# A change to a kernel

A Trainium2 kernel in raw Bass. Each change is traced through the code before it is run; then its result is given, and at the end why.

## The inputs

From the reference program:

~~~python
D_MODEL = 1024
BATCH = 1
SEQ = 256
DEPTH = 1
GDN_HEADS = 4
GDN_DK = 128
GDN_DV = 128
ML_HEADS = 4
ML_DK = 128
ML_DV = 128
CONV_WIDTH = 4
CHUNK = 64
GATE_SOFTCAP = 15.0
N_EXPERTS = 32
TOP_K = 4
D_EXPERT = 1024
SWIGLU_LIMIT = 7.0
SWIGLU_ALPHA = 1.702
EXPERT_BLOCK = 256
NORM_EPS = 1e-6
GDN_QK = GDN_HEADS * GDN_DK
GDN_V = GDN_HEADS * GDN_DV
ML_QK = ML_HEADS * ML_DK
ML_V = ML_HEADS * ML_DV
IN_WIDTHS = (GDN_QK, GDN_QK, GDN_V, GDN_V, GDN_HEADS, GDN_HEADS,
             ML_QK, ML_QK, ML_V, ML_V, ML_HEADS, ML_HEADS,
             D_MODEL, D_MODEL)
D_IN = sum(IN_WIDTHS)
SPLIT_POINTS = [int(s) for s in np.cumsum(IN_WIDTHS)[:-1]]
kernel_name = "hybrid_gdn_mlstm_moe_block"
~~~

The reference program's inputs, by name, type and shape:

~~~text
x: float32 [1, 256, 1024]
norm_mix: float32 [1, 1024]
w_in: float32 [1, 1024, 6160]
gdn_conv: float32 [1, 4, 1536]
gdn_a_log: float32 [1, 4]
gdn_dt_bias: float32 [1, 4]
gdn_norm: float32 [1, 128]
ml_conv: float32 [1, 4, 1024]
ml_b_i: float32 [1, 4]
ml_b_f: float32 [1, 4]
ml_norm: float32 [1, 512]
w_up_gdn: float32 [1, 512, 1024]
w_up_ml: float32 [1, 512, 1024]
w_out: float32 [1, 1024, 1024]
norm_ffn: float32 [1, 1024]
w_router: float32 [1, 1024, 32]
b_router: float32 [1, 32]
w_gate_up: float32 [1, 32, 1024, 2048]
b_gate_up: float32 [1, 32, 2048]
w_down: float32 [1, 32, 1024, 1024]
b_down: float32 [1, 32, 1024]
norm_final: float32 [1024]
~~~

## The kernel

This version passes the check below. Parts that the changes do not touch are left out, as marked.

~~~python
from contextlib import ExitStack
import concourse.bass as bass
from concourse import mybir
F32 = mybir.dt.float32
I32 = mybir.dt.int32
U32 = mybir.dt.uint32
BF16 = mybir.dt.bfloat16
ALU = mybir.AluOpType
ACT = mybir.ActivationFunctionType
AX = mybir.AxisListType
P = 128
GATE_SOFTCAP = 15.0
# ... lines 13 to 16 left out
HALF = 512
SLOTS = 64
RING = 8
DOUBLES = 10
MIXER_PLACES = 4
PIECE = 2048
TAPS = 4
def decoder_layer(nc, x, norm_mix, w_in, gdn_conv, gdn_a_log, gdn_dt_bias, gdn_norm, ml_conv,
                  ml_b_i, ml_b_f, ml_norm, w_up_gdn, w_up_ml, w_out, norm_ffn, w_router,
                  b_router, w_gate_up, b_gate_up, w_down, b_down, norm_final, out):
    _, S, D = x.shape
    E = w_router.shape[2]
    FE = w_down.shape[2]
    H = gdn_a_log.shape[1]
    DH = gdn_norm.shape[1]
    T = S // P
    KC = D // P
    HC = H * DH // P
# ... lines 35 to 56 left out
    PW = PIECE // KC
# ... lines 58 to 62 left out
    OUT_FIRST = UP_FIRST + 4
    MOE_FIRST = OUT_FIRST + 4
    GU, DN = 0, 1
    doubles, released = [], []
    def weights_of(g):
        return GROUPS[g][:1] if g == SHARED else GROUPS[g]
    def fetch_down(g):
        doubles.extend((DN, col, side) for side in range(2) for col in weights_of(g))
    for g in range(N_GROUPS):
        a, b = GROUPS[g]
        doubles.extend((GU, a, i) for i in range(KC // 2))
        if g != SHARED:
            released.extend((GU, a, i) for i in range(KC // 2))
        if g > 0:
            fetch_down(g - 1)
            released.extend((DN, col, side) for side in range(2) for col in weights_of(g - 1))
        if g != SHARED:
            doubles.extend((GU, b, i) for i in range(KC // 2))
# ... lines 81 to 83 left out
    doubles.extend((GU, LONE, i) for i in range(KC // 2))
    released.extend((GU, LONE, i) for i in range(KC // 2))
    fetch_down(N_GROUPS - 1)
    released.extend((DN, col, side) for side in range(2) for col in weights_of(N_GROUPS - 1))
    doubles.extend((DN, LONE, side) for side in range(2))
    released.extend((DN, LONE, side) for side in range(2))
    release_of = {d: i for i, d in enumerate(released)}
    assert len(set(doubles)) == len(release_of) == 6 * E
    with ExitStack() as ctx:
        def sb(name, shape, dt=F32):
            return ctx.enter_context(nc.sbuf_tensor(name, shape, dt))
        sems = {}
        def sem(name):
            if name not in sems:
                sems[name] = ctx.enter_context(nc.semaphore(name))
            return sems[name]
        ring = sb("ring", [P, DOUBLES, 2 * PIECE])
# ... lines 101 to 104 left out
        def mixer_only(n):
            at_early[0] += n
            assert at_early[0] <= 2 * PIECE
# ... lines 108 to 110 left out
        xs = sb("xs", [P, T, D])
        hn = sb("hn", [P, T, D])
# ... lines 113 to 130 left out
        om = hn[:, 0, :].rearrange("p (t c) -> p t c", t=T)
        og = hn[:, 1, :].rearrange("p (t c) -> p t c", t=T)
        scal_rows = ltm[0:4 * H, 0, :, :].rearrange("p t i -> p (t i)")
        scr = cvm[:, 2 * HC - 2:2 * HC, :].rearrange("p a s -> p (a s)")
        ident = sb("ident", [P, P])
# ... lines 136 to 148 left out
        fnorm = sb("fnorm", [P, D])
# ... lines 150 to 168 left out
        ss = sb("ss", [P, 2 * H])
        rstd = sb("rstd", [P, 2 * H])
# ... lines 171 to 190 left out
        picked = sb("picked", [3 * E, 2, SLOTS], BF16)
        load8 = sb("load8", [P, E])
        top8 = sb("top8", [P, 8])
        top8i = sb("top8i", [P, 8], U32)
        heavy = sb("heavy", [P, 1])
        shift27 = sb("shift27", [P, 1])
        of_last = sb("of_last", [P, T])
        at_heavy = sb("at_heavy", [P, E])
        moved = sb("moved", [P, T, E])
        of_heavy = sb("of_heavy", [P, T])
        ids = sb("ids", [1, XCOLS], I32)
        ecol = sb("ecol", [P, 1])
        rankT = cvm[0:E, 2 * HC - 2, :]
        eq = dead_k[:, S:S + T * TOP_K * E].rearrange("p (t j e) -> p t j e", t=T, j=TOP_K)
        at_prm = [0]
        def by_expert(n):
            at_prm[0] += n
            return prm[0:E, at_prm[0] - n:at_prm[0]]
        again, order, cntc, heavy_col = by_expert(MORE), by_expert(MORE), by_expert(1), by_expert(1)
# ... lines 210 to 219 stand in the diff
        xT = cvg[:, 0:4, :].rearrange("p a (b s) -> p (a b) s", b=2)
        act = cvg[:, 4:8, :].rearrange("p (e a) s -> p e (a s)", e=2)
        actT = cvg[:, 8:12, :].rearrange("p (e a) s -> p e (a s)", e=2)
        glu_g = cvm[:, 0:2, :].rearrange("p a s -> p (a s)")
        glu_u = cvm[:, 2:4, :].rearrange("p a s -> p (a s)")
        glu_s = cvm[:, 4:6, :].rearrange("p a s -> p (a s)")
        scat_left = onehot
        actT_left = act[:, 1, :]
        ysb = vb[:, :, :, :].rearrange("p h t i -> p (h t i)")
        bdn = ysb[0:E, :]
        logitsT = dead_k[0:E, 0:S]
        x2T = cvg[:, 0:KC, :]
        def landed(eng, j):
# ... lines 233 to 238 stand in the diff
            place_at[d], turn_at[d] = s, turns[s]
            turns[s] += 1
        def full(place):
# ... lines 242 to 247 stand in the diff
        def here(eng, d):
            name, before = full(place_at[d])
            eng.wait_ge(sem(name), 16 * (before + turn_at[d] + 1))
        def done_with(eng, d):
            eng.wait_ge(sem("double_done"), release_of[d] + 1)
        def gate_up_done(eng, g, e):
            if g == SHARED and e == 0:
                eng.wait_ge(sem("shared_first_done"), 1)
            else:
                done_with(eng, (GU, LONE if g == N_GROUPS else weights_of(g)[min(e, len(weights_of(g)) - 1)], KC // 2 - 1))
        def down_done(eng, g):
            done_with(eng, (DN, weights_of(g)[-1], 1))
        def left_count(eng):
            return eng.value_load(n_left[0:1, 0:1], min_val=0, max_val=EXTRA)
        w_in_v = w_in.rearrange("l (k p) c -> p (l k) c", p=P)
        up_v = [w.rearrange("l (k p) c -> p (l k) c", p=P) for w in (w_up_ml, w_up_gdn)]
        out_v = w_out.rearrange("l (k p) c -> p (l k) c", p=P)
        gu_v = w_gate_up.rearrange("l e (i p j) c -> (l e) p i (j c)", p=P, j=2)
        dn_v = w_down.rearrange("l e (m p j) c -> (l e) p m (j c)", p=P, j=4)
        def by_block(place, k):
            return place.rearrange("p (k c) -> p k c", k=k)
        def slot3(s, k):
            return by_block(ring[:, s // 2, (s % 2) * PIECE:(s % 2 + 1) * PIECE], k)
        block = ctx.enter_context(nc.Block())
        @block.sync
        def _(sp):
            for t in range(T):
                sp.dma_start(xs[:, t, :], x.rearrange("b (t p) d -> p (b t) d", p=P)[:, t, :]).then_inc(sem(f"x{t}_loaded"), 16)
            at = 0
            for src, name in ((gdn_conv, "l w (c p) -> (l w c) p"), (ml_conv, "l w (c p) -> (l w c) p"),
                              (norm_mix, "l (c p) -> (l c) p"), (norm_ffn, "l (c p) -> (l c) p")):
                v = src.rearrange(name, p=P)
                sp.dma_start(prm[at:at + v.shape[0], :], v).then_inc(sem("prm_loaded"), 16)
                at += v.shape[0]
            for dst, src in ((sbias[:, 0:H], gdn_dt_bias), (sbias[:, 2 * H:3 * H], ml_b_i), (sbias[:, 3 * H:4 * H], ml_b_f),
                            (alog[:, :], gdn_a_log)):
                sp.dma_start(dst, src.rearrange("l c -> (l c)").partition_broadcast(P)).then_inc(sem("sbias_loaded"), 16)
            def put(s, src, k):
                sp.dma_start(slot3(s, k), src).then_inc(sem(f"w_full{s}"), 16)
            def fetch(i, e):
                kind, col, part = doubles[i]
                src = (gu_v, dn_v)[kind][bass.ds(e, 1), :, part, :].rearrange("e p c -> p e c")
                sp.dma_start(by_block(double(doubles[i]), 1), src).then_inc(sem(full(place_at[doubles[i]])[0]), 16)
            def fixed(col):
                return STAND_IN + 1 + col
            for j in range(MOE_FIRST):
                if j >= RING:
                    sp.wait_ge(sem("piece_done"), j - RING + 1)
                if j < N_IN:
                    put(j % RING, w_in_v[:, :, in_cols[j]:in_cols[j] + PW], KC)
                elif j < OUT_FIRST:
                    i = j - UP_FIRST
                    put(j % RING, up_v[i // 2][:, :, (i % 2) * HALF:(i % 2 + 1) * HALF], HC)
                else:
                    i = j - OUT_FIRST
                    put(j % RING, out_v[:, 2 * i:2 * i + 2, :], 2)
                if j == RING:
                    fetch(0, fixed(0))
            for i in range(1, DOUBLES):
                s = ring_order[i]
                if s == 5:
                    sp.wait_ge(sem("piece_done"), N_IN - 1)
                elif s == 8:
                    sp.wait_ge(sem("piece_done"), N_IN)
                elif s == 9:
                    sp.wait_ge(sem("piece_done"), MOE_FIRST)
                elif s in (6, 7):
                    sp.wait_ge(sem("og_ready"), T)
                else:
                    sp.wait_ge(sem("piece_done"), UP_FIRST + 2 * s + 2)
# ... lines 318 to 324 stand in the diff
                        sp.wait_ge(sem("items_ready"), 1)
# ... lines 326 to 331 stand in the diff
                    one = sp.value_load(ids[0:1, bass.ds(LEFT + n, 1)], min_val=0, max_val=E - 1)
                    sp.wait_ge(sem("sums_done"), n * T + T)
                    for i in range(6):
                        src = gu_v[bass.ds(one, 1), :, i, :] if i < 4 else dn_v[bass.ds(one, 1), :, i - 4, :]
                        sp.dma_start(by_block(ring[:, i, :], 1),
                                     src.rearrange("e p c -> p e c")).then_inc(sem(full(i)[0]), 16)
            for t in range(T):
                sp.wait_ge(sem("result_ready"), t + 1)
                sp.dma_start(out.rearrange("b (t p) d -> p (b t) d", p=P)[:, t, :], hn[:, t, :]).then_inc(sem("stored"), 16)
            sp.wait_ge(sem("stored"), 16 * T)
        @block.gpsimd
        def _(pool):
            n = [0]
            def link(ins):
                n[0] += 1
                ins.then_inc(sem("pool_step"), 1)
                pool.wait_ge(sem("pool_step"), n[0])
            link(pool.memset(ident[:, :], 0.0))
            pool.affine_select(out=ident[:, :], in_=ident[:, :], compare_op=ALU.not_equal, fill=1.0, base=0,
                               pattern=[[-1, P]], channel_multiplier=1).then_inc(sem("ident_ready"), 1)
# ... lines 352 to 382 left out
            for i in range(3):
                own = slice(i * E, (i + 1) * E)
# ... lines 385 to 391 left out
        assert MOE_FIRST % RING == 0
        @block.tensor
        def _(pe):
            def proj(j):
# ... lines 396 to 401 left out
                w = slot3(j % RING, KC)
# ... lines 403 to 410 left out
            def transposes(src, banks, signal):
                for i, s in enumerate(src):
                    mm = pe.transpose(B[banks[i // 4]][:, (i % 4) * P:(i % 4 + 1) * P], s, ident[:, :])
                    if i % 4 == 3 or i == len(src) - 1:
# ... lines 415 to 429 left out
            def keep_busy(n, at=7):
                for i in range(n):
                    pe.matmul(B[at][:, 0:P], ident[:, :], ident[:, :], start=True, stop=True)
            keep_busy(12)
            pe.wait_ge(sem("prm_loaded"), 64)
            pe.transpose(B[4][:, 0:96], prm[:, :], ident[0:96, 0:96]).then_inc(sem("prm_turned"), 1)
            keep_busy(8)
            for t in range(T):
                pe.wait_ge(sem("hn_ready"), t + 1)
                transposes([hn[:, t, k * P:(k + 1) * P] for k in range(KC)], [2 * t, 2 * t + 1], "h_turned")
# ... lines 440 to 445 left out
            for t in range(T):
                mm = pe.transpose(B[5][:, t * 4 * H:(t + 1) * 4 * H], scal_rows[:, t * P:(t + 1) * P], ident[0:4 * H, 0:4 * H])
# ... lines 448 to 453 left out
            pe.matmul(B[5][:, 64 + 2 * H:64 + 4 * H], triu[:, :], g8[:, 1, :], start=True, stop=False,
                      skip_group_check=True)
            pe.matmul(B[5][:, 64 + 3 * H:64 + 4 * H], ones[:, :], g8[:, 0, H:2 * H], start=False, stop=True,
                      skip_group_check=True)
            pe.matmul(B[5][:, 96:96 + H], ones[:, :], g8[:, 0, 0:H], start=True, stop=True,
                      skip_group_check=True).then_inc(sem("cum_done"), 1)
            proj(2)
            pe.wait_ge(sem("row_source_ready"), 1)
            for t in range(T):
                pe.transpose(B[5][0:2 * H, 128 + t * P:128 + (t + 1) * P], rowsrc[:, t, :], ident[:, :])
            for t in range(T):
                mm = pe.transpose(B[4][0:H, 128 + t * P:128 + (t + 1) * P], acol[:, t, :], ident[:, :])
# ... lines 466 to 473 left out
            for t in range(T):
                mm = pe.transpose(B[5][:, 480 + t * H:480 + (t + 1) * H], cmrow[:, t * P:(t + 1) * P], ident[0:H, 0:H])
            mm.then_inc(sem("runmax_turned"), 1)
            def spread(src, first, banks, signal):
                n = src.shape[0]
                for h in range(H):
                    mm = pe.matmul(B[banks[h // 2]][:, (h % 2) * S:(h % 2 + 1) * S],
                                   ident[0:n, first + h:first + h + 1].to_broadcast([n, P]), src[:, :],
# ... lines 482 to 508 left out
            def level_t1(m):
                pe.wait_ge(sem("level_ready"), m + 1)
                per_head((0, 1), "t1_done",
                         lambda h, t: (ltm[:, h, t, :], ident[:, :] if m == 0 else inv[:, h, t, :]))
# ... lines 513 to 581 left out
            def lift(i):
# ... lines 583 to 588 left out
                src = cvm[:, 0:HC, :]
                w = slot3(j % RING, HC)
                for c in range(4):
                    for k in range(HC):
                        mm = pe.matmul(B[6 + c // 2][:, (c % 2) * S:(c % 2 + 1) * S], w[:, k, c * P:(c + 1) * P],
                                       src[:, k, :], start=(k == 0), stop=(k == HC - 1))
                mm.then_inc(sem("piece_done"), 1)
            def lift_chunk(i, t, banks):
                landed(pe, UP_FIRST + 2 + i)
                w = slot3((UP_FIRST + 2 + i) % RING, HC)
                for c in range(4):
                    for k in range(HC):
                        at = (c % 2) * S + t * P
                        mm = pe.matmul(B[banks[c // 2]][:, at:at + P], w[:, k, c * P:(c + 1) * P],
# ... lines 603 to 626 left out
            def out_product(i, k, t, n):
                kk = 2 * i + k
                return pe.matmul(B[2 * t + n], gate_g[:, kk, t * P:(t + 1) * P],
                                 slot3((OUT_FIRST + i) % RING, 2)[:, k, n * HALF:(n + 1) * HALF],
# ... lines 631 to 645 left out
            for t in range(T):
                pe.wait_ge(sem("x2_ready"), t + 1)
                transposes([xs[:, t, k * P:(k + 1) * P] for k in range(KC)], [4 + 2 * t, 5 + 2 * t], "x2_turned")
# ... lines 649 to 656 left out
            for t in range(T):
                mm = pe.transpose(B[1][:, t * E:(t + 1) * E], logitsT[:, t * P:(t + 1) * P], ident[0:E, 0:E])
            mm.then_inc(sem("logits_done"), 1)
            def gather(n, b):
                for k in range(KC // 2 * b, KC // 2 * (b + 1)):
                    for t in range(T):
                        by_row = hn[:, t, :].rearrange("s (i p j) -> s i j p", p=P, j=2)
# ... lines 664 to 666 left out
            def open_gate_up(n, e):
# ... lines 668 to 670 left out
                for half in range(2):
                    for side in range(2):
                        at = side * FE + half * HALF
                        pe.matmul(B[4 + half][side * SLOTS:(side + 1) * SLOTS, :], picked[:, e, :], bgu[:, at:at + HALF],
                                  start=True, stop=False, skip_group_check=True)
            def gate_up_row(k, e, w, after=None):
                for half in range(2):
                    for side in range(2):
                        at = side * FE + half * HALF
                        mm = pe.matmul(B[4 + half][side * SLOTS:(side + 1) * SLOTS, :], xT[:, k, e * SLOTS:(e + 1) * SLOTS],
                                       w[:, (k % 2) * PIECE + at:(k % 2) * PIECE + at + HALF], start=False,
                                       stop=(k == KC - 1), skip_group_check=True)
                return mm
            def gate_up(n, e):
# ... lines 685 to 687 left out
                    pe.wait_ge(sem("xT_ready"), n * 2 + 2)
                elif e == 1:
                    pe.wait_ge(sem("xT_ready"), 2)
                if e == 1:
                    open_gate_up(n, 1)
                for i in range(KC // 2):
                    if n == 0 and e == 0 and i % 2 == 0:
                        pe.wait_ge(sem("xT_ready"), i // 2 + 1)
                    d = (GU, col, i)
                    here(pe, d)
                    for k in (2 * i, 2 * i + 1):
                        mm = gate_up_row(k, e, double(d))
                    if not keeps:
                        mm.then_inc(sem("double_done"), 1)
                    elif i == KC // 2 - 1:
                        mm.then_inc(sem("shared_first_done"), 1)
            def down(n, sides=(0, 1)):
                if sides[0] == 0:
                    pe.wait_ge(sem("turned_copied"), n * 2 + 2)
# ... lines 707 to 715 stand in the diff
                                mm = pe.matmul(B[6 + half][e * SLOTS:(e + 1) * SLOTS, :], actT[:, e, at:at + SLOTS],
                                               by_block(double(of[e]), 4)[:, j, half * HALF:(half + 1) * HALF],
                                               start=(side == 0 and j == 0), stop=(side == 1 and j == 3),
# ... lines 719 to 726 stand in the diff
                                       by_block(w, 4)[:, j, half * HALF:(half + 1) * HALF],
                                       start=(side == 0 and j == 0), stop=(side == 1 and j == 3),
                                       skip_group_check=True)
                return mm
            def turn_act(n, e, to):
                pe.wait_ge(sem("act_ready"), n * 2 + (e + 1))
                by_row = act[:, e, :].rearrange("s (p j) -> s j p", j=4)
                for c in range(4):
                    mm = pe.transpose(B[to][:, c * P:(c + 1) * P], by_row[:, c, :], ident[:, :])
                mm.then_inc(sem("act_turned"), 1)
            def turn_weighted(n, to):
                pe.wait_ge(sem("weighted_ready"), n * (2 * T) + 2 * T)
                for t in range(T):
                    mm = pe.transpose(B[to][:, t * P:(t + 1) * P], weighted[:, t, :], ident[:, :])
                mm.then_inc(sem("weighted_turned"), 1)
            def scatter(n):
                pe.wait_ge(sem("y_copied"), n * 2 + 2)
                pe.wait_ge(sem("scat_ready"), n + 1)
                for t in range(T):
                    for half in range(2):
                        mm = pe.matmul(B[2 * t + half], scat[:, t, :], ysb[:, half * HALF:(half + 1) * HALF],
                                       start=False, stop=False, skip_group_check=True)
                mm.then_inc(sem("scattered"), 1)
            def seed_sums():
# ... lines 751 to 753 left out
                for t in range(T):
                    for half in range(2):
                        pe.matmul(B[2 * t + half], gatesT[:, t * P:(t + 1) * P], bdn[:, half * HALF:(half + 1) * HALF],
                                  start=True, stop=False, skip_group_check=True)
# ... lines 758 to 760 left out
            at = T * E
            pe.matmul(B[1][:, at:at + E], striu[:, :], chosen[:, 0, :], start=True, stop=True)
            pe.matmul(B[1][:, at + E:at + 2 * E], striu[:, :], chosen[:, 1, :], start=True, stop=False)
            pe.matmul(B[1][:, at + E:at + 2 * E], ones[:, :], chosen[:, 0, :], start=False,
# ... lines 765 to 771 left out
            for t in range(T):
                pe.transpose(B[0][0:E, t * P:(t + 1) * P], gates[:, t, :], ident[:, :])
            for t in range(T):
                pe.transpose(B[1][0:E, t * P:(t + 1) * P], lg[:, t, :], ident[:, :])
# ... lines 776 to 779 left out
            mm.then_inc(sem("counts_done"), 1)
            gate_up(0, 0)
            pe.wait_ge(sem("again_ready"), 1)
            pe.matmul(B[0][0:E, S + 8:S + 8 + MORE], striu[0:E, 0:E], again[:, :], start=True, stop=True)
            pe.matmul(B[0][:, S + 16:S + 16 + MORE], ones[0:E, :], again[:, :], start=True, stop=True).then_inc(sem("order_done"), 1)
            pe.wait_ge(sem("onehot_ready"), 4 * T)
            gather(1, 1)
            gather(1, 0)
            gate_up(0, 1)
            pe.wait_ge(sem("placed_ready"), 1)
            for t in range(T):
                pe.matmul(B[0][:, 32 + t * EXTRA:32 + (t + 1) * EXTRA], gatesT[:, t * P:(t + 1) * P], placed[:, :],
                          start=True, stop=True)
            for t in range(T):
                pe.matmul(B[0][:, 64 + t * EXTRA:64 + (t + 1) * EXTRA], rankT[:, t * P:(t + 1) * P], placed[:, :],
                          start=True, stop=False)
                pe.matmul(B[0][:, 64 + t * EXTRA:64 + (t + 1) * EXTRA], ones[0:E, :], shift[:, :], start=False, stop=True)
            pe.matmul(B[0][:, 96:96 + EXTRA], ecol[0:E, :].to_broadcast([E, P]), placed[:, :], start=True,
                      stop=True).then_inc(sem("extra_done"), 1)
            turn_act(0, 0, 2)
# ... lines 800 to 810 stand in the diff
                turn_act(n, 0, 6)
                scatter(n - 1)
                pe.wait_ge(sem("onehot_ready"), n * (2 * T) + 4 * T)
                gather(n + 1, 1)
                pe.wait_ge(sem("turned_copied"), n * 2 + 1)
                gather(n + 1, 0)
                pe.wait_ge(sem("xT_ready"), n * 2 + 3)
                turn_act(n, 1, 7)
                pe.wait_ge(sem("xT_ready"), n * 2 + 4)
                turn_weighted(n, 6)
                open_gate_up(n + 1, 0)
            last = N_GROUPS - 1
            gate_up(N_GROUPS, 0)
            pe.wait_ge(sem("scat_ready"), N_GROUPS)
            down(last, (0,))
            turn_act(N_GROUPS, 0, 4)
            turn_weighted(N_GROUPS, 5)
            pe.wait_ge(sem("turned_copied"), N_GROUPS * 2 + 1)
            pe.wait_ge(sem("scat_ready"), N_GROUPS + 1)
            keep_busy(8, 4)
            down(last, (1,))
            def scatter_lone():
                for t in range(T):
                    for half in range(2):
                        own = slice(half * SLOTS, (half + 1) * SLOTS)
                        mm = pe.matmul(B[2 * t + half], scat_left[own, t, :], ysb[own, half * HALF:(half + 1) * HALF],
                                       start=False, stop=True, skip_group_check=True)
# ... lines 838 to 845 stand in the diff
            for mm in scatter_lone():
                mm.then_inc(sem("sums_done"), 1)
            left = left_count(pe)
            with pe.If(left > 0):
                with pe.Fori(0, left) as n:
                    pe.wait_ge(sem("picked_ready"), n + ROUNDS * 2 + 1)
                    for k in range(KC):
                        for t in range(T):
                            by_row = hn[:, t, :].rearrange("s (i p j) -> s i j p", p=P, j=2)
                            pe.matmul(B[6 + k // 4][:, (k % 4) * P:(k % 4 + 1) * P], by_row[:, k // 2, k % 2, :],
                                      onehot[:, t, :], start=(t == 0), stop=(t == T - 1))
                    for t in range(T):
                        mm = pe.transpose(B[5][:, t * P:(t + 1) * P], weighted[:, t, :], ident[:, :])
                    mm.then_inc(sem("weighted_turned"), 1)
                    pe.wait_ge(sem("scat_ready"), n + ROUNDS + 1)
                    for half in range(2):
                        for side in range(2):
                            at = side * FE + half * HALF
                            pe.matmul(B[4 + half][side * SLOTS:(side + 1) * SLOTS, :], picked[:, 0, :], bgu[:, at:at + HALF],
                                      start=True, stop=False, skip_group_check=True)
# ... lines 866 to 869 left out
                    mm.then_inc(sem("double_done"), 1)
                    pe.wait_ge(sem("act_ready"), n + ITEMS + 1)
                    by_row = act[:, 0, :].rearrange("s (p j) -> s j p", j=4)
                    for c in range(4):
                        mm = pe.transpose(B[6][:, c * P:(c + 1) * P], by_row[:, c, :], ident[:, :])
                    mm.then_inc(sem("act_turned"), 1)
                    pe.wait_ge(sem("turned_copied"), n + ITEMS + 1)
                    for side in range(2):
                        left_here(pe, 4 + side, n)
                        mm = down_lone(side, ring[:, 4 + side, :])
                    mm.then_inc(sem("double_done"), 1)
                    pe.wait_ge(sem("y_copied"), n * 2 + ROUNDS * 2 + 2)
                    for mm in scatter_lone():
                        mm.then_inc(sem("sums_done"), 1)
        @block.vector
        def _(dve):
# ... lines 886 to 894 left out
            dve.memset(rstd[:, :], 1.0).then_inc(sem("root_warm"), 1)
            link(dve.memset(sbias[:, H:2 * H], 0.0))
            def mean_square(norm, t):
                dve.wait_ge(sem("x_squared"), norm * T + t + 1)
                dve.tensor_scalar(ss[:, t:t + 1], ss[:, t:t + 1], 1.0 / D, NORM_EPS, ALU.mult,
                                  ALU.add).then_inc(sem("mean_square_ready"), 1)
            def normalised(norm, t, done):
                dve.wait_ge(sem("root_ready"), norm * T + t + 1)
                link(dve.reciprocal(rstd[:, t:t + 1], rstd[:, t:t + 1]))
                dve.tensor_scalar(hn[:, t, :], xs[:, t, :], rstd[:, t:t + 1], None, ALU.mult).then_inc(sem(done), 1)
# ... lines 905 to 928 left out
            def conv(j):
                for c in range(2):
# ... lines 931 to 933 left out
                    elif i < 4 * HC:
# ... lines 935 to 937 left out
                    src = B[6 + j % 2][:, c * S:(c + 1) * S]
                    if c == 0:
                        dve.wait_ge(sem("conv_tap3"), 2 * j + 2)
                    for tap in (2, 1, 0):
                        d = TAPS - 1 - tap
                        w = prmT[:, col + tap * stride:col + tap * stride + 1]
                        ins = dve.scalar_tensor_tensor(out=dst[:, d:], in0=src[:, 0:S - d], scalar=w, in1=dst[:, d:],
# ... lines 945 to 997 left out
            for h in range(H):
                src = B[4 + h // 2][:, (h % 2) * S:(h % 2 + 1) * S]
                link(dve.tensor_scalar(pt[:, h, 0:2, :].rearrange("p b i -> p (b i)"), src, acol[:, 0, h:h + 1], 0.0,
                                       ALU.subtract, ALU.max))
                ins = dve.tensor_scalar(pt[:, h, 2, :], src[:, P:S], acol[:, 1, h:h + 1], 0.0, ALU.subtract, ALU.max)
# ... lines 1003 to 1030 left out
            ib = bc(ident[:, :].unsqueeze(1), [P, H * T, P])
# ... lines 1032 to 1046 left out
            def level_dve(m, between=None):
                for b in range(2):
                    dve.wait_ge(sem("t1_done"), 2 * m + b + 1)
                    ins = dve.tensor_copy(t18[:, b * HALF:(b + 1) * HALF], B[b])
# ... lines 1051 to 1055 left out
                if m < len(LEVELS) - 1:
                    for b in range(2):
                        dve.wait_ge(sem("p_done"), 2 * (m - 1) + b + 1)
                        v = invf[:, b * HALF:(b + 1) * HALF]
                        link(dve.tensor_tensor(v, v, B[2 + b], ALU.add))
                for b in range(2):
                    dve.wait_ge(sem("q_done"), 2 * (m - 1) + b + 1)
                    v = invTf[:, b * HALF:(b + 1) * HALF]
# ... lines 1064 to 1098 left out
            def head_norm(o, scratch, t, col):
                v = o[:, t, :]
                link(dve.tensor_tensor(scratch, v, v, ALU.mult))
                link(dve.tensor_reduce(ss[:, col:col + H], scratch.rearrange("p (h i) -> p h i", h=H), AX.X, ALU.add))
# ... lines 1103 to 1106 left out
            dve.tensor_scalar(ss[:, :], ss[:, :], 1.0 / DH, NORM_EPS, ALU.mult, ALU.add).then_inc(sem("ml_ms_ready"), 1)
# ... lines 1108 to 1110 left out
            def gated(o, t, norm, gate, done, signals):
                v = o[:, t, :]
                v3 = v.rearrange("p (h i) -> p h i", h=H)
                link(dve.tensor_tensor(v3, v3, bc(rstd[:, t * H:(t + 1) * H].unsqueeze(2), [P, H, P]), ALU.mult))
# ... lines 1115 to 1120 left out
            link(dve.reciprocal(rstd[:, :], rstd[:, :]))
# ... lines 1122 to 1137 left out
            def gdn_rows(t):
                head_norm(og, scr, t, t * H)
                v = ss[:, t * H:(t + 1) * H]
                dve.tensor_scalar(v, v, 1.0 / DH, NORM_EPS, ALU.mult, ALU.add).then_inc(sem("gdn_ms_ready"), 1)
                dve.wait_ge(sem("gdn_root"), t + 1)
                v = rstd[:, t * H:(t + 1) * H]
# ... lines 1144 to 1178 left out
            for i in range(2):
                dve.wait_ge(sem("piece_done"), UP_FIRST + 2 + i + 1)
                for b in range(2):
                    at = slice(4 * i + 2 * b, 4 * i + 2 * b + 2)
                    v = gate_g[:, at, :].rearrange("p c s -> p (c s)")
                    link(dve.tensor_tensor(v, v, B[(6, 4)[i] + b], ALU.mult))
                    ins = dve.tensor_tensor(v, v, gate_m[:, at, :].rearrange("p c s -> p (c s)"), ALU.add)
# ... lines 1186 to 1188 left out
            def residual(t, done, wait=None):
                for n in range(2):
                    if wait:
                        wait(2 * t + n)
                    v = xs[:, t, n * HALF:(n + 1) * HALF]
                    ins = dve.tensor_tensor(v, v, B[2 * t + n], ALU.add)
                    if n == 0:
                        link(ins)
                ins.then_inc(sem(done), 1)
            def out_bank(i):
                if i < 2 * T - 1:
                    dve.wait_ge(sem("out_bank_done"), i + 1)
                else:
                    dve.wait_ge(sem("piece_done"), MOE_FIRST)
# ... lines 1203 to 1209 left out
            residual(0, "x2_ready", out_bank)
            mean_square(1, 0)
            residual(1, "x2_ready", out_bank)
# ... lines 1213 to 1237 left out
            def glu(n, e):
# ... lines 1239 to 1241 left out
                both = bank45[:, :, :].rearrange("p b (f two) -> p b f two", two=2)
# ... lines 1243 to 1278 left out
            for t in range(T):
                ins = dve.scalar_tensor_tensor(out=lg[:, t, :], in0=B[1][:, t * E:(t + 1) * E], scalar=rstd[:, t:t + 1],
# ... lines 1281 to 1363 left out
            x3 = lambda at: B[0][:, at:at + T * EXTRA].rearrange("p (t k) -> p t k", t=T)
# ... lines 1365 to 1386 left out
            dve.tensor_copy(ysb[SLOTS:P, HALF:D], B[5][SLOTS:P, :]).then_inc(sem("y_copied"), 1)
            left = left_count(dve)
            with dve.If(left > 0):
                with dve.Fori(0, left) as n:
                    dve.wait_ge(sem("sums_done"), n * T + T)
                    for t in range(T):
                        for e in range(2):
                            pos = posx[:, t, bass.ds(LEFT + n, 1)]
                            dve.tensor_scalar(onehot[:, t, e * SLOTS:(e + 1) * SLOTS], siota[:, :], pos, None,
                                              ALU.is_equal).then_inc(sem("onehot_ready"), 1)
                            dve.tensor_scalar(weighted[:, t, e * SLOTS:(e + 1) * SLOTS], siota[:, :], pos,
                                              gatex[:, t, bass.ds(LEFT + n, 1)], ALU.is_equal,
# ... lines 1399 to 1401 left out
                    dve.tensor_copy(picked[:, 0, :], bc(pick[:, bass.ds(LEFT + n, 1)], [3 * E, SLOTS])).then_inc(sem("picked_ready"), 1)
                    dve.wait_ge(sem("weighted_turned"), n + ROUNDS + 1)
                    for b in range(2):
                        dve.tensor_tensor(xT[:, 4 * b:4 * b + 4, :], B[6 + b].rearrange("p (k s) -> p k s", k=4),
                                          bc(ffn_rows[:, 4 * b:4 * b + 4].unsqueeze(2), [P, 4, P]),
                                          ALU.mult).then_inc(sem("xT_ready"), 1)
                    dve.wait_ge(sem("xT_ready"), n * 2 + ROUNDS * 2 + 2)
                    dve.tensor_copy(scat_left.rearrange("p t i -> p (t i)"),
                                    B[5][:, 0:T * P]).then_inc(sem("scat_ready"), 1)
                    dve.wait_ge(sem("double_done"), n * 2 + len(doubles) + 1)
                    both = bank45[:, :, :].rearrange("p b (f two) -> p b f two", two=2)
                    g2 = glu_g.rearrange("p (b f) -> p b f", b=2)
                    u2 = glu_u.rearrange("p (b f) -> p b f", b=2)
                    dve.tensor_scalar(g2, both[:, :, :, 0], SWIGLU_LIMIT, None, ALU.min).then_inc(sem("glu_g_ready"), 1)
                    dve.tensor_scalar(u2, both[:, :, :, 1], SWIGLU_LIMIT, -SWIGLU_LIMIT, ALU.min,
                                      ALU.max).then_inc(sem("gu_taken"), 1)
                    dve.wait_ge(sem("glu_g_ready"), n + ITEMS + 1)
                    dve.wait_ge(sem("gu_taken"), n + ITEMS + 1)
                    dve.scalar_tensor_tensor(out=glu_u, in0=glu_u, scalar=1.0, in1=glu_g, op0=ALU.add,
                                             op1=ALU.mult).then_inc(sem("glu_u_ready"), 1)
                    dve.wait_ge(sem("glu_u_ready"), n + ITEMS + 1)
                    dve.wait_ge(sem("glu_s_ready"), n + ITEMS + 1)
# ... lines 1424 to 1437 stand in the diff
            se.wait_ge(sem("root_warm"), 1)
            se.activation(rstd[:, :], rstd[:, :], ACT.Sqrt).then_inc(sem("root_warmed"), 1)
            se.dma_start(wsc[:, :, 0:2 * H], w_in_v[:, :, c_ga:c_ga + 2 * H]).then_inc(sem("scal_loaded"), 16)
            se.dma_start(wsc[:, :, 2 * H:4 * H], w_in_v[:, :, c_mi:c_mi + 2 * H]).then_inc(sem("scal_loaded"), 16)
            def squares(t):
                se.activation(hn[:, t, :], xs[:, t, :], ACT.Square, accum_out=ss[:, t:t + 1]).then_inc(sem("x_squared"), 1)
            def root(norm, t):
                se.wait_ge(sem("mean_square_ready"), norm * T + t + 1)
                se.activation(rstd[:, t:t + 1], ss[:, t:t + 1], ACT.Sqrt).then_inc(sem("root_ready"), 1)
            for t in range(T):
                se.wait_ge(sem(f"x{t}_loaded"), 16)
                squares(t)
            for t in range(T):
                root(0, t)
            se.dma_start(gnorm[:, :], gdn_norm.rearrange("l c -> (l c)").partition_broadcast(P)).then_inc(sem("tail_params"), 16)
            se.dma_start(mnorm[:, :], ml_norm.rearrange("l c -> (l c)").partition_broadcast(P)).then_inc(sem("tail_params"), 16)
            se.dma_start(brt[:, :], b_router.rearrange("l c -> (l c)").partition_broadcast(P)).then_inc(sem("tail_params"), 16)
            se.dma_start(fnorm[:, :], norm_final.partition_broadcast(P)).then_inc(sem("tail_params"), 16)
            se.dma_start(wr[:, :, :], w_router.rearrange("l (k p) e -> p (l k) e", p=P)).then_inc(sem("tail_params"), 16)
            se.dma_start(ffn_rows[:, :].rearrange("p (i j) -> p i j", j=2),
# ... lines 1458 to 1468 left out
            def tap3(j):
                se.wait_ge(sem("piece_done"), j + 1)
                for c in range(2):
# ... lines 1472 to 1474 left out
                    elif i < 4 * HC:
# ... lines 1476 to 1478 left out
                    at = col + (TAPS - 1) * stride
                    se.activation(dst, B[6 + j % 2][:, c * S:(c + 1) * S], ACT.Identity,
                                  scale=prmT[:, at:at + 1]).then_inc(sem("conv_tap3"), 1)
# ... lines 1482 to 1488 left out
            def square(first):
                se.wait_ge(sem("conv_silu"), first + HC)
                se.activation(attn[:, :, :, :].rearrange("p h t i -> p h (t i)"), cvg[:, first:first + HC, :],
                              ACT.Square).then_inc(sem("squares_ready"), 1)
# ... lines 1493 to 1534 left out
            for j in range(CONV_PIECES, N_IN):
# ... lines 1536 to 1538 left out
                if j < GATE_FIRST:
                    dst, func = ((mv_s, ACT.Identity), (z_s, ACT.Silu), (mo_s, ACT.Sigmoid))[(j - NAT_FIRST) // 2]
                    o = dst[:, :, (j % 2) * PW:(j % 2 + 1) * PW]
                    src = B[6 + j % 2].rearrange("p (t c) -> p t c", t=T)
                else:
                    i = j - GATE_FIRST
                    o = (gate_g if i < 4 else gate_m)[:, 2 * (i % 4):2 * (i % 4) + 2, :].rearrange("p c s -> p (c s)")
                    src, func = B[6 + j % 2], ACT.Sigmoid
                se.activation(o, src, func).then_inc(sem("proj_taken"), 1)
                if j == 18:
                    se.wait_ge(sem("ml_ms_ready"), 1)
                    se.activation(rstd[:, :], ss[:, :], ACT.Sqrt).then_inc(sem("ml_root"), 1)
            for t in range(T):
                se.wait_ge(sem("gdn_ms_ready"), t + 1)
                se.activation(rstd[:, t * H:(t + 1) * H], ss[:, t * H:(t + 1) * H], ACT.Sqrt).then_inc(sem("gdn_root"), 1)
            for t in range(T):
                se.wait_ge(sem("x2_ready"), t + 1)
                squares(t)
# ... lines 1557 to 1564 left out
            def take_turned(n, e, at):
                se.wait_ge(sem("act_turned"), n * 2 + (e + 1))
                se.activation(actT[:, e, :], B[at], ACT.Identity).then_inc(sem("turned_copied"), 1)
            def take_y(n):
                down_done(se, n)
                for half in range(2):
                    se.activation(ysb[:, half * HALF:(half + 1) * HALF], B[6 + half], ACT.Identity).then_inc(sem("y_copied"), 1)
# ... lines 1572 to 1576 left out
            for n in range(1, N_GROUPS):
                sigmoid(n, 0)
                take_y(n - 1)
                sigmoid(n, 1)
                take_turned(n, 0, 6)
                take_turned(n, 1, 7)
            sigmoid(N_GROUPS, 0)
            se.wait_ge(sem("act_turned"), N_GROUPS * 2 + 1)
            se.activation(actT_left, B[4], ACT.Identity).then_inc(sem("turned_copied"), 1)
            take_y(N_GROUPS - 1)
            done_with(se, (DN, LONE, 1))
            se.wait_ge(sem("scattered"), N_GROUPS)
            se.activation(ysb[0:SLOTS, 0:HALF], B[4][0:SLOTS, :], ACT.Identity).then_inc(sem("y_copied"), 1)
            left = left_count(se)
            with se.If(left > 0):
                with se.Fori(0, left) as n:
                    se.wait_ge(sem("glu_g_ready"), n + ITEMS + 1)
                    se.activation(glu_s, glu_g, ACT.Sigmoid, scale=SWIGLU_ALPHA).then_inc(sem("glu_s_ready"), 1)
                    se.wait_ge(sem("act_turned"), n + ITEMS + 1)
                    se.activation(actT_left, B[6], ACT.Identity).then_inc(sem("turned_copied"), 1)
# ... lines 1597 to 1606 stand in the diff
        "ml_norm", "w_up_gdn", "w_up_ml", "w_out", "norm_ffn", "w_router", "b_router", "w_gate_up", "b_gate_up",
        "w_down", "b_down", "norm_final"]
def kernel(**inputs):
    import numpy as np
    import concourse.bacc as bacc
    from concourse.bass_utils import run_bass_kernel_spmd
    nc = bacc.Bacc("TRN2", target_bir_lowering=False, num_devices=1, dynamic_dma_scratch_size=1024)
    arrays, args = {}, []
    for name in _INS:
        a = np.ascontiguousarray(inputs[name])
        arrays[f"in_{name}"] = a
        args.append(nc.dram_tensor(f"in_{name}", a.shape, mybir.dt.from_np(a.dtype), kind="ExternalInput").ap())
    out = nc.dram_tensor("out_0", inputs["x"].shape, F32, kind="ExternalOutput").ap()
    decoder_layer(nc, *args, out)
    r = run_bass_kernel_spmd(nc, [arrays], core_ids=[0])
    return r.results[0]["out_0"]
~~~

## The check

Each version is built for the chip and then run in the instruction-level simulator with its race detector on. The run must end, and the outputs must be finite and agree with the reference within bounds. A version can fail by a data race, a semaphore race, a deadlock, NaN or inf, wrong values, a read of memory that it has not written, or a refusal by the build. The simulator fills memory that was never written with NaN and refuses most reads of bytes that still belong to an earlier tile. The race detector takes semaphore waits and drains, with what follows from them, as order. Queue order serves between TensorE's matmuls and transposes, except in the row-tile case below; on another engine it does not order a compute instruction's write after an earlier compute instruction's read, whatever the distance. It also counts as data races, when nothing orders them, two engines on one PSUM bank and 32-partition quadrant, reads included; two matmuls from different row tiles of one tiling mode into one bank and quadrant; and two Pool instructions in which different Q7 cores both read or both write the same 16 partitions, the cores being counted from each operand's start partition. A wait on an engine's compute instruction covers its earlier compute instructions. Most reads of SBUF or PSUM bytes last written under another tensor's name are refused, padding included.

## Change 1, to the kernel above

~~~diff
--- before.py
+++ after.py
@@ -210,10 +210,10 @@
         totals = sb("totals", [P, MORE])
         place = by_expert(MORE * EXTRA).rearrange("e (r k) -> e r k", r=MORE)
         placed, shift = by_expert(EXTRA), by_expert(EXTRA)
-        bank = [ctx.enter_context(nc.psum_tensor(f"bank{i}", [P, HALF], F32)) for i in range(4)]
+        sums = [ctx.enter_context(nc.psum_tensor(f"bank{2 * t}{2 * t + 1}", [P, 2, HALF], F32)) for t in range(T)]
         bank45 = ctx.enter_context(nc.psum_tensor("bank45", [P, 2, HALF], F32))
         bank67 = ctx.enter_context(nc.psum_tensor("bank67", [P, 2, HALF], F32))
-        B = [b[:, :] for b in bank] + [bank45[:, 0, :], bank45[:, 1, :], bank67[:, 0, :], bank67[:, 1, :]]
+        B = [sums[t][:, n, :] for t in range(T) for n in range(2)] + [bank45[:, 0, :], bank45[:, 1, :], bank67[:, 0, :], bank67[:, 1, :]]
         onehot = ltm[:, 0, :, :]
         weighted = ltm[:, 1, :, :]
         scat = ltm[:, 2, :, :]
@@ -233,6 +233,7 @@
             eng.wait_ge(sem(f"w_full{j % RING}"), 16 * (j // RING + 1))
         def double(d):
             return ring[:, place_at[d], :]
+        HALVED = doubles[-4:]
         place_at, turn_at, turns = {}, {}, [0] * DOUBLES
         for i, d in enumerate(doubles):
             s = ring_order[i] if i < DOUBLES else place_at[released[i - DOUBLES]]
@@ -242,6 +243,13 @@
             if place < MIXER_PLACES:
                 return f"w_full{2 * place}", MOE_FIRST // RING
             return f"ring_full{place}", 0
+        def second_full(d):
+            return f"w_full{2 * HALVED.index(d) + 1}"
+        def half_here(eng, d, half):
+            if half == 0:
+                here(eng, d)
+            else:
+                eng.wait_ge(sem(second_full(d)), 16 * (MOE_FIRST // RING + 1))
         def left_here(eng, place, n):
             name, before = full(place)
             eng.wait_ge(sem(name), n * 16 + 16 * (before + turns[place] + 1))
@@ -318,7 +326,7 @@
                 assert doubles[i][1] < FIXED
                 fetch(i, fixed(doubles[i][1]))
             expert = {col: fixed(col) for col in range(FIXED)}
-            for i in range(DOUBLES, len(doubles)):
+            for i in range(DOUBLES, len(doubles) - len(HALVED)):
                 col = doubles[i][1]
                 if col not in expert:
                     if len(expert) == FIXED:
@@ -326,6 +334,15 @@
                     expert[col] = sp.value_load(ids[0:1, col:col + 1], min_val=0, max_val=E - 1)
                 sp.wait_ge(sem("double_done"), i - DOUBLES + 1)
                 fetch(i, expert[col])
+            def fetch_half(d, half):
+                at = slice(half * PIECE, (half + 1) * PIECE)
+                src = dn_v[bass.ds(expert[d[1]], 1), :, d[2], at].rearrange("e p c -> p e c")
+                sp.dma_start(by_block(double(d)[:, at], 1), src).then_inc(sem(second_full(d) if half else full(place_at[d])[0]), 16)
+            for pair in (HALVED[0:2], HALVED[2:3], HALVED[3:4]):
+                sp.wait_ge(sem("double_done"), doubles.index(pair[-1]) - DOUBLES + 1)
+                for half in range(2):
+                    for d in pair:
+                        fetch_half(d, half)
             left = left_count(sp)
             with sp.If(left > 0):
                 with sp.Fori(0, left) as n:
@@ -707,9 +724,12 @@
                     pe.wait_ge(sem("xT_ready"), n * 2 + 4)
                 for side in sides:
                     of = [(DN, weights_of(n)[min(e, len(weights_of(n)) - 1)], side) for e in range(2)]
-                    for d in of:
-                        here(pe, d)
                     for j in range(4):
+                        for d in of:
+                            if d in HALVED:
+                                half_here(pe, d, j // 2)
+                            elif j == 0:
+                                here(pe, d)
                         at = j * P + side * SLOTS
                         for half in range(2):
                             for e in range(2):
@@ -719,8 +739,10 @@
                                                skip_group_check=True)
                                 if j == 3 and half == 1 and (e == 1 or of[0] != of[1]):
                                     mm.then_inc(sem("double_done"), 1)
-            def down_lone(side, w):
+            def down_lone(side, w, wait=None):
                 for j in range(4):
+                    if wait and j % 2 == 0:
+                        wait(j // 2)
                     at = j * P + side * SLOTS
                     for half in range(2):
                         mm = pe.matmul(B[4 + half][half * SLOTS:(half + 1) * SLOTS, :], actT_left[:, at:at + SLOTS],
@@ -800,11 +822,18 @@
             turn_weighted(0, 1)
             open_gate_up(1, 0)
             turn_act(0, 1, 3)
+            def add_residual():
+                for t in range(T):
+                    for half in range(2):
+                        pe.matmul(B[2 * t + half], ident[:, :], xs[:, t, half * HALF:(half + 1) * HALF],
+                                  start=False, stop=False, skip_group_check=True)
             for n in range(1, N_GROUPS):
                 gate_up(n, 0)
                 pe.wait_ge(sem("scat_ready"), n)
                 if n == 1:
                     seed_sums()
+                if n == 4:
+                    add_residual()
                 down(n - 1)
                 gate_up(n, 1)
                 pe.wait_ge(sem("y_copied"), n * 2)
@@ -838,8 +867,7 @@
                     yield mm
             for side in range(2):
                 d = (DN, LONE, side)
-                here(pe, d)
-                down_lone(side, double(d)).then_inc(sem("double_done"), 1)
+                down_lone(side, double(d), lambda half: half_here(pe, d, half)).then_inc(sem("double_done"), 1)
                 if side == 0:
                     scatter(last)
             pe.wait_ge(sem("y_copied"), N_GROUPS * 2 + 2)
@@ -1424,14 +1452,12 @@
                     dve.tensor_tensor(act[:, 0, :], glu_u, glu_s, ALU.mult).then_inc(sem("act_ready"), 1)
                     dve.wait_ge(sem("sums_done"), n * T + 2 * T)
             for t in range(T):
-                dve.wait_ge(sem("sums_done"), t + 1)
-                residual(t, "x3_ready")
-            for t in range(T):
                 mean_square(2, t)
             for t in range(T):
                 dve.wait_ge(sem("root_ready"), 2 * T + t + 1)
                 link(dve.reciprocal(rstd[:, t:t + 1], rstd[:, t:t + 1]))
-                dve.scalar_tensor_tensor(out=hn[:, t, :], in0=xs[:, t, :], scalar=rstd[:, t:t + 1], in1=fnorm[:, :],
+                dve.scalar_tensor_tensor(out=hn[:, t, :].rearrange("p (n c) -> p n c", n=2), in0=sums[t][:, :, :],
+                                         scalar=rstd[:, t:t + 1], in1=fnorm[:, :].rearrange("p (n c) -> p n c", n=2),
                                          op0=ALU.mult, op1=ALU.mult).then_inc(sem("result_ready"), 1)
         @block.scalar
         def _(se):
@@ -1597,10 +1623,12 @@
                     se.wait_ge(sem("double_done"), n * 2 + len(doubles) + 2)
                     se.activation(ysb[0:SLOTS, 0:HALF], B[4][0:SLOTS, :], ACT.Identity).then_inc(sem("y_copied"), 1)
                     se.activation(ysb[SLOTS:P, HALF:D], B[5][SLOTS:P, :], ACT.Identity).then_inc(sem("y_copied"), 1)
+                    se.wait_ge(sem("sums_done"), n * T + 2 * T)
             se.activation(rstd[:, :], rstd[:, :], ACT.Sqrt).then_inc(sem("root_warmed"), 1)
             for t in range(T):
-                se.wait_ge(sem("x3_ready"), t + 1)
-                squares(t)
+                se.wait_ge(sem("sums_done"), t + 1)
+                se.activation(xs[:, t, :].rearrange("p (n c) -> p n c", n=2), sums[t][:, :, :], ACT.Square,
+                              accum_out=ss[:, t:t + 1]).then_inc(sem("x_squared"), 1)
             for t in range(T):
                 root(2, t)
 _INS = ["x", "norm_mix", "w_in", "gdn_conv", "gdn_a_log", "gdn_dt_bias", "gdn_norm", "ml_conv", "ml_b_i", "ml_b_f",
~~~

### Trace

1. Hunks in order.
 - `bank0..3` become `sums[t]`, `[P, 2, HALF]`, and `B[0..3]` become `sums[t][:, n, :]`.
 - `HALVED = doubles[-4:]` is new.
 - `second_full` and `half_here` name `w_full1,3,5,7`.
 - SP's main loop stops four doubles short; `fetch_half` loads the last four in 2048-column halves.
 - `down` moves its waits inside the `j` loop, and `down_lone` gains `wait`.
 - `add_residual` at n == 4 adds `ident` times `xs` into `B[0..3]`; the lone call site passes a lambda.
 - DVE loses its final `sums_done` waits and `residual`; its last product reads `sums[t]`.
 - ScalarE gains a loop-end wait, then squares `sums[t]` into `xs` with `accum_out=ss`.

2. PSUM space. `T = 256/128 = 2`, so `sums` is two tensors of 2*512*4 = 4096 bytes, four banks. With `bank45` and `bank67` the total is 16 KiB, all eight banks, the same as before. `B[2*t + n]` is `sums[t][:, n, :]`, one bank of `[P, 512]`, so matmul slices keep their meaning. The names used by writers and final readers are both `sums`.

3. Which doubles are halved? The assertion gives 6*32 = 192 doubles. With one lone weight, one shared weight and pairs otherwise, 1 + 1 + 2*15 = 32 gives 16 groups. The choice of `SHARED` stands in left-out lines. If the last group is a pair, the tail is (a,0), (b,0), (a,1), (b,1), (LONE,0), (LONE,1), and `HALVED` is its last four. If it were the shared group, the four would be (a,0), (a,1) and the lone pair; `down` tests membership per double, so it works there too.

4. Are all halves addressed correctly? `double(d)` is 4096 wide. `at` is 0:2048 or 2048:4096. `by_block(w, 4)[:, j, ...]` gives rows of 1024, so j = 0, 1 lie in half 0 and j = 2, 3 in half 1, which matches `j // 2` in `down` and the `j % 2 == 0` test in `down_lone`. The source slice is `[1, 128, 2048]`, rearranged to `[128, 1, 2048]`, equal to the destination. `expert[d[1]]` was filled by earlier fetches of the same weight's gate-up doubles.

5. Semaphore values. Half 0 adds 16 to `full(place)`, exactly what the whole double added, so `here` and `left_here` keep their counts. Could half 1 collide? `full` uses `w_full0,2,4,6` or `ring_full`; the mixer used every `w_full` exactly `MOE_FIRST // RING` times, by `assert MOE_FIRST % RING == 0`. One further 16 makes `16 * (MOE_FIRST // RING + 1)`. Each odd name is used by one half only, so no two of these halves in flight share a semaphore. The Trainium skill warns in its DMA page that a shared count can fill from two transfers; that case is avoided.

6. Does the SP wait deadlock or come too early? For the pair, `doubles.index((b,1))` is 189, giving `double_done >= 180`; the lone two wait for 181 and 182. Counting `released` back from 192: lone downs are 190–191, last group downs 186–189, lone gate-ups 182–185. So all three waits need only releases up to index 181, before any last-group down. Neither waits on its own consumption. (a,1) formerly needed 179 and now needs 180, a later and safe point.

7. `down` for side 1 of the last group waits on half 0 at j = 0, 1 and half 1 at j = 2, 3. Its `double_done` increments remain at j == 3, after half 1 is waited on. `down_lone` is called at once in the loop, so the lambda sees the current `d`. In the left-over loop `wait` is None and `left_here` stands before it.

8. `add_residual`. At n = 1 `seed_sums` writes all 512 columns of each bank with `start=True`, setting the written bits. The Trainium skill's PSUM page says a matmul without the first flag adds where the bit is set. At n = 4 the addition follows scatters 0 to 2; with 16 groups n = 4 occurs once. Later turns go to banks 4 to 7, so nothing resets banks 0 to 3. `ident` is a float32 identity.

9. Are the `xs` bytes right at that point? PE waited on `x2_ready` for both t before transposing `xs`. The old end added `B` to that same `xs`, so it had to stay intact. The residual is counted once: the final DVE addition is gone.

10. New `xs` write by ScalarE. Earlier readers are PE (`add_residual`), DVE and ScalarE's own `squares`. It follows `se.wait_ge(sem("sums_done"), t + 1)`. That PE increment comes after `add_residual` and after PE's waits on products derived from DVE's and ScalarE's earlier reads, including `x_squared` through the normalisation. The same chain covers `ss`: the old `root(1, t)` read reaches DVE by `root_ready`, then PE, then ScalarE. Ordering is by semaphores, not by queue.

11. Left-over passes. With left > 0, `sums_done` already stands at T, so `t + 1` alone would pass early. The added `sums_done >= n * T + 2 * T` closes this: n = 0 asks for 4, and PE's second `scatter_lone` brings 2 to 4. `y_copied` is signalled before that wait, so PE is not blocked by it. With left = 0 the `t + 1` waits suffice.

12. Bank conflicts at the end. ScalarE may read `sums[0]` while PE finishes `sums[1]`: banks 0–1 against 2–3. DVE reads `sums[t]` after `root_ready >= 2T + t + 1`. Both squares precede both roots on ScalarE, and a wait on a root covers earlier ScalarE instructions, so DVE and ScalarE never read one bank together. PE is finished by then through `sums_done`.

13. Removed DVE waits. Writing `hn` formerly followed `sums_done`; it now follows `sums_done` through ScalarE, `x_squared` and `root_ready`. PE's reads of `hn` in `gather` and the left loop are before it. `mean_square(2, t)` waits for 2T + t + 1 = 5, 6, which three norms of two squares supply.

14. Operand rules. DVE has one PSUM tensor, one SBUF tensor and a pointer scalar, which is legal. The Trainium skill's advanced details allow one instruction to read several PSUM banks, and ScalarE's 1024 elements are below its 4K PSUM limit. The accumulator adds along the free dimension; a three-dimensional pattern with a `[P, 1]` result is its least familiar form, and no printed line forbids it. `x3_ready` loses its writer and its waiters together.

15. No fault was found. The riskiest new access is ScalarE's read of `sums` with its overwrite of `xs`; the `sums_done` waits, including the one at loop end, close it. The forecast is a pass, with remaining doubt in the three-dimensional accumulator form and left-out lines.

Verdict before the run: it passes the check (chance of passing: 86 in 100).

### Result

The version passed the check.

## Why change 1 passed

A near version failed with a semaphore race:

~~~text
SemaphoreRace: PE (I-5327) waits for semaphore $117 ring_full6 >= 304, which can be met by SP (I-1407) (incremented it to 304) and also by SP (I-1417) (incremented it to 320): on hardware the wait may pass after either.
~~~

From that version to this one:

~~~diff
--- before.py
+++ after.py
@@ -239,12 +239,16 @@
             s = ring_order[i] if i < DOUBLES else place_at[released[i - DOUBLES]]
             place_at[d], turn_at[d] = s, turns[s]
-            turns[s] += 2 if d in HALVED else 1
+            turns[s] += 1
         def full(place):
             if place < MIXER_PLACES:
                 return f"w_full{2 * place}", MOE_FIRST // RING
             return f"ring_full{place}", 0
+        def second_full(d):
+            return f"w_full{2 * HALVED.index(d) + 1}"
         def half_here(eng, d, half):
-            name, before = full(place_at[d])
-            eng.wait_ge(sem(name), 16 * (before + turn_at[d] + 1 + half))
+            if half == 0:
+                here(eng, d)
+            else:
+                eng.wait_ge(sem(second_full(d)), 16 * (MOE_FIRST // RING + 1))
         def left_here(eng, place, n):
             name, before = full(place)
@@ -334,5 +338,5 @@
                 at = slice(half * PIECE, (half + 1) * PIECE)
                 src = dn_v[bass.ds(expert[d[1]], 1), :, d[2], at].rearrange("e p c -> p e c")
-                sp.dma_start(by_block(double(d)[:, at], 1), src).then_inc(sem(full(place_at[d])[0]), 16)
+                sp.dma_start(by_block(double(d)[:, at], 1), src).then_inc(sem(second_full(d) if half else full(place_at[d])[0]), 16)
             for pair in (HALVED[0:2], HALVED[2:3], HALVED[3:4]):
                 sp.wait_ge(sem("double_done"), doubles.index(pair[-1]) - DOUBLES + 1)
~~~

The riskiest place is the split of each of the last four doubles into two SP transfers, issued with no wait between them, so both can be in flight before PE's wait on the first half has passed.

The near version sent both halves to one semaphore, `full(place_at[d])[0]`, with waits `16 * (before + turn_at[d] + 1 + half)`. On `ring_full6`, whose base is 0, the wait for 304 is 16 × 19 and 320 is the next 16. I-1407 and I-1417 are likely a double's first and second halves, which the message does not say. Nothing makes I-1417's increments follow PE's wait or the increments that the wait counts, so increments of either can fill the count.

The rule is in the Trainium skill's DMA page: two transfers in flight on one semaphore can pass a wait before the first has landed. The message reports that race; stale bytes from it on a chip are not run.

Here half 1 increments `w_full{2 * HALVED.index(d) + 1}`, that is 1, 3, 5 and 7, each used once more after the mixer's `MOE_FIRST // RING` loads. The wait is `16 * (MOE_FIRST // RING + 1)`. `full` only names `w_full0`, 2, 4, 6 or `ring_full`, so half 0 keeps its own semaphore and `turns[s] += 1` keeps `left_here` right.

Another new hazard, early `sums_done` in the left-over loop, is closed by `se.wait_ge(sem("sums_done"), n * T + 2 * T)`.

The trace in hindsight. The forecast was right. Step 5 decided it: it found that half 1's semaphores are disjoint from those `full` returns and that each is used by one half only, the exact point where the near version failed. The counts recompute: waits of 180, 181 and 182, `sums_done` 4 for the first left-over trip, `x_squared` 5 and 6. Step 3 rested partly on left-out group tables, and step 10's ordering chain on left-out waits; the pass found no race there in the simulator. Step 14's doubt about a three-dimensional ScalarE input with an accumulator is settled for the build and simulator only.

To carry over. When one load is split into two transfers so that its first part can be consumed early, check that the two parts increment different semaphores, or that the second is issued only after the wait on the first or after the first's completion increments. Then check that every later count on each reused semaphore still adds up.
